# A change to a kernel

A Trainium2 kernel in raw Bass. Each change is traced through the code before it is run; then its result is given, and at the end why.

## The inputs

From the reference program:

~~~python
D_MODEL = 1024
BATCH = 1
SEQ = 128
DEPTH = 2
DEC_BATCH = 1
DEC_SEQ = 512
PAST_LEN = 128
GRID_W = 64
EPS = 1e-6
ROPE_THETA = 10000.0
CHUNK = 128
Q_BLOCK = 128
ATT_HEAD_DIM = 64
ATT_WIDTH = D_MODEL // 2
ATT_HEADS = ATT_WIDTH // ATT_HEAD_DIM
ATT_KV_HEADS = ATT_HEADS // 4
ATT_KV_WIDTH = ATT_KV_HEADS * ATT_HEAD_DIM
SSD_WIDTH = D_MODEL // 2
SSD_HEAD_DIM = 64
SSD_HEADS = SSD_WIDTH // SSD_HEAD_DIM
SSD_GROUPS = 2
SSD_STATE = 64
SSD_CONV = 5
SSD_XBC = SSD_WIDTH + 2 * SSD_GROUPS * SSD_STATE
L0_IN = ATT_WIDTH + 2 * ATT_KV_WIDTH + SSD_WIDTH + SSD_XBC + 2 * SSD_HEADS
RET_HEADS = 4
RET_QK_WIDTH = D_MODEL
RET_V_WIDTH = 2 * D_MODEL
RET_DK = RET_QK_WIDTH // RET_HEADS
RET_DV = RET_V_WIDTH // RET_HEADS
L1_IN = 2 * RET_QK_WIDTH + 2 * RET_V_WIDTH
D_FF = -(-8 * D_MODEL // (3 * 256)) * 256
kernel_name = "hybrid_ssd_gqa_retention_diffusion_step"
F32 = jnp.float32
~~~

The reference program's inputs, by name, type and shape:

~~~text
x_prompt: float32 [1, 128, 1024]
x_sample: float32 [1, 512, 1024]
c: float32 [1, 1024]
cache_k0: float32 [1, 128, 2, 64]
cache_v0: float32 [1, 128, 2, 64]
state_ssd0: float32 [1, 2, 8, 64, 64]
state_ret1: float32 [1, 2, 4, 256, 512]
c_ctx: float32 [1024]
l0_w_ada: float32 [1024, 6144]
l0_b_ada: float32 [6144]
l0_norm_mix: float32 [1024]
l0_norm_ffn: float32 [1024]
l0_w_in: float32 [1024, 2064]
l0_w_out: float32 [1024, 1024]
l0_q_gain: float32 [64]
l0_k_gain: float32 [64]
l0_conv_w: float32 [5, 768]
l0_conv_b: float32 [768]
l0_dt_bias: float32 [2, 8]
l0_a_log: float32 [2, 8]
l0_d_skip: float32 [8]
l0_ssd_gain: float32 [512]
l0_w_gate: float32 [1024, 2816]
l0_w_up: float32 [1024, 2816]
l0_w_down: float32 [2816, 1024]
l1_w_ada: float32 [1024, 6144]
l1_b_ada: float32 [6144]
l1_norm_mix: float32 [1024]
l1_norm_ffn: float32 [1024]
l1_w_in: float32 [1024, 6144]
l1_w_out: float32 [2048, 1024]
l1_decay: float32 [2, 4]
l1_ret_gain: float32 [2048]
l1_w_gate: float32 [1024, 2816]
l1_w_up: float32 [1024, 2816]
l1_w_down: float32 [2816, 1024]
final_norm: float32 [1024]
~~~

## The kernel

This version passes the check below. Parts that the changes do not touch are left out, as marked.

~~~python
import itertools
import concourse.bass as bass
from concourse import mybir
from contextlib import ExitStack, contextmanager
P = 128
D = 1024
KT = D // P
N_CTX = 128
N_LAT = 512
N = N_CTX + N_LAT
TT = N // P
GRID_W = 64
LT = N_LAT // P
HALF = N // 2
PAST = 128
EPS = 1e-6
HD = 64
NH = 8
NKV = 2
ATT_W = NH * HD
KV_W = NKV * HD
QKV_W = ATT_W + 2 * KV_W
# ... lines 23 to 35 left out
W = 256
SLOT = KT * W
# ... lines 38 to 50 left out
        self.e, self.last = eng, own
# ... lines 52 to 54 left out
    def up(self, name, k=1):
        self.last = name
        return self.told(name, k)
# ... lines 58 to 62 left out
    def next(self, name, k=1):
        self.took[name] = self.took.get(name, 0) + k
        return self.value(name, self.took[name])
# ... lines 66 to 85 left out
SIGNALS = {
# ... lines 87 to 89 left out
    "first_in0 first_in1 first_in2 first_in3 first_in4 first_in5 first_in6 first_in7": "a panel of the first modulation",
# ... lines 91 to 97 left out
    "ada_used row_in ada_turned mod_read gain_ready": "a panel multiplied, its rows (layer 1: its sums by partition) in SBUF, turned to columns; columns read; gains made",
    "sq_done stat mean root": "squares of all tiles but the last added, then those of the last made; sums over partitions (on TensorE), their mean, its root",
    "rinv rb": "1/rms of each token, on every partition",
    "normed h_hi h_ready": "a tile normed and scaled, its high part, its low part",
    "x_T x_T_read pads": "x turned, copied; the zeros around the convolved rows, then those of the spread log decays",
# ... lines 103 to 114 left out
    "c2_ready s0_ready fill_ready": "C on both halves, identity and masks; the cached states in place; the selectors' rows filled",
# ... lines 116 to 125 left out
    "qk_in rope_done v_half v_made kp_made kw_ready": "q and k off the banks, rotated; v made over half of the features; a tile of v (layer 0: of the first projection) made; the prompt's k turned, decayed",
# ... lines 127 to 147 left out
def trunk_kernel(nc, I, O):
# ... lines 149 to 152 left out
    with ctx:
# ... lines 154 to 162 left out
        squares = sb("squares", [P, 4, P])
        ident, upto, onward, ones = (squares[:, n, :] for n in range(4))
        b_ada = sb("b_ada", [P, 2, 48])
        vec = sb("vec", [P, N_ROWS])
        scond = sb("scond", [P, KT, 32])
        mod = [sb(f"mod{l}", [P, 48, 2]) for l in range(2)]
        ada_row = sb("ada_row", [P, W])
        fold = sb("fold", [P, 2])
# ... lines 171 to 178 left out
        h32 = sb("h32", [P, N])
        ada_sum = [tbuf[:, i, 0:2 * W].rearrange("p (c n) -> p c n", c=2) for i in range(2)]
        nbuf = (tbuf[:, 0, :], tbuf[:, 1, :], h32, sq)
# ... lines 182 to 192 left out
        dt_t = [h32[:, i * TT * DTS:(i + 1) * TT * DTS].rearrange("p (t c) -> p t c", c=DTS) for i in range(4)]
        dtT = sq[0:DTS, :]
        y_buf = (h32[:, :], sq[:, :])
# ... lines 196 to 223 left out
        qkv = sb("qkv", [P, TT, QKV_W])
        sb.at = h_at
        first_raw = [sb(f"first_raw{s}", [P, SLOT]) for s in range(5)]
        first_slots = ada_raw + first_raw + [raw[1]]
# ... lines 228 to 273 left out
        yg_hi, yg_lo = sb("yg_hi", [P, VT, N], f32r), sb("yg_lo", [P, VT, N], f32r)
        yg_end = sb.at
        yR = qk
        v_low = sb("v_low", [P, LT, DV], f32r)
        ret_end = sb.at
        sb.at = yg_at
        S0_high, qk_high = sb("S0_high", [P, 2, 2, DV], f32r), sb("qk_high", [P, 4, N], f32r)
        sc_high = [sb("sc_high0", [P, N_LAT], f32r)]
        assert sb.at <= yg_end
        sb.at = scratch_at
        qg_high = sb("qg_high", [P, 2, N_LAT], f32r)
        sb.at = tbuf_at
        q_low = sb("q_low", [P, 2, N], f32r)
        sc_high.append(sb("sc_high1", [P, N_LAT], f32r))
        sb.at = ret_end
        sb.at = phase_at
        gq = sb("gq", [P, 6, 2, N], f32r)
        t_hi, t_lo = sb("t_hi", [P, KT, N], f32r), sb("t_lo", [P, KT, N], f32r)
        silu2, c2, gu2, z2 = sb("silu2", [P, N]), sb("c2", [P, N]), sb("gu2", [P, N]), sb("z2", [P, 2, HALF])
        sb.at = phase_at + 2 * 2 * 4 * N
        h_full = sb("h_full", [P, KT, N])
        sb.at = tbuf_at
        sums = sb("sums", [P, 3, 4 * P])
        sb.at = scratch_at
        sum4 = sb("sum4", [P, 4 * P])
        sb.at = h_at
        x_gain = sb("x_gain", [P, KT, N])
        sb.at = phase_at
        y_out = sb("y_out", [P, TT, D])
        acc = ctx.enter_context(nc.psum_tensor("acc", [P, 4, 512], f32))
        mix = ctx.enter_context(nc.psum_tensor("mix", [P, 4, 512], f32))
        accf, mixf = (t[:, :, :].rearrange("p a b -> p (a b)") for t in (acc, mix))
# ... lines 306 to 311 stand in the diff
        V_BANKS = [acc[:, t, :] for t in range(4)] + [mix[:, 3, :]]
        S = {name: ctx.enter_context(nc.semaphore(name)) for names in SIGNALS for name in names.split()}
        block = ctx.enter_context(nc.Block())
        SEGS = [(0, slice(0, N_CTX), slice(0, N_CTX), 0),
                (0, slice(N_CTX, HALF), slice(N_CTX, HALF), 1),
                (1, slice(0, HALF), slice(HALF, N), 1)]
        PARTS = [(slice(0, N_CTX), 0), (slice(N_CTX, N), 1)]
        tok = lambda t: slice(t * P, (t + 1) * P)
        pad = lambda t: slice(0, P) if t == 0 else slice(4 + t * P, 4 + (t + 1) * P)
        LAT = slice(4 + P, 4 + P + N_LAT)
        four = lambda a: a.rearrange("p (h n) -> p h n", h=4)
        R_of = lambda t: R_all[:, t, :]
        X_ORDER, R_ORDER = (1, 4, 2, 3, 0), (1, 4, 0, 2, 3)
        chunks = [(t, g) for t in range(TT) for g in range(2)]
        e_of = lambda u, d: four(nbuf[(2 * u + d) % 4][:, 0:4 * P])
        LOCAL = mix[:, 0, :]
        ecums = lambda s: [("ecum", t, g) for t in X_ORDER[2 * s:2 * s + 2] for g in range(2)]
        expos = lambda u: [("expo", u, d) for d in range(2)]
        RING = ecums(0) + expos(0) + ecums(1) + [e for u in range(1, 2 * TT) for e in expos(u)]
        ring_at = {e: k for k, e in enumerate(RING)}
        made_at = lambda kind, k: sum(e[0] == kind for e in RING[:k + 1])
        ADA_SLOTS = (ada_raw[0], raw[0], raw[1])
        ADA_DVE, ADA_PE = range(8, 12), range(12, ADA_JOBS)
        ring_slot = lambda n: (n - 8) % 3
        pair = lambda r: acc[:, 2 * r:2 * r + 2, 0:HALF]
        halves = lambda t: t.rearrange("p (b n) -> p b n", b=2)
        pairs = [(t, i) for t in range(1, TT) for i in range(4)]
        NP = len(pairs)
        turned = lambda p: 2 + 3 * p
        q0, k0 = ada_raw[1][:, 0:4 * P], ada_raw[1][:, 4 * P:5 * P]
        nmax0 = ada_raw[1][:, 5 * P:5 * P + NH]
        probs0, pT0 = attT[:, 2:4, P:N], attT[:, 0:2, P:N]
# ... lines 344 to 367 left out
        def _(eng):
# ... lines 369 to 372 left out
            def load(dst, src, name):
                k = dst.shape[1]
                for a, b in ((0, k // 2), (k // 2, k)):
                    eng.dma_start(dst[:, a:b, :], src[:, a:b, :]).then_inc(S[name], sp.up(name, 16))
# ... lines 377 to 382 left out
            def panel(src, cols=W):
                s = slot()
                k = src.shape[1]
                load(raw[s][:, 0:k * cols].rearrange("p (k n) -> p k n", n=cols), src, f"raw_in{s}")
# ... lines 387 to 392 left out
            def first_panel(n):
                dst = first_slots[n][:, :].rearrange("p (k n) -> p k n", n=W)
                load(dst, kpn(I["l0_w_ada"])[:, :, n * W:(n + 1) * W], f"first_in{n}")
            def ada_panel(w, n):
                s = ada[0] % 2
                ada[0] += 1
                if sp.due("ada_used", 2):
                    eng.wait_ge(S["ada_used"], sp.now("ada_used", 2))
                load(ada_raw[s][:, :].rearrange("p (k n) -> p k n", n=W), kpn(w)[:, :, bass.ds(n, W)], f"ada_in{s}")
            ins = eng.dma_start(squares[:, :, :], I["squares"].rearrange("n p m -> p n m"))
# ... lines 403 to 408 left out
            for i, n in enumerate(FIRST_JOBS):
# ... lines 410 to 412 left out
            sp.skip("ada_used", 8)
            eng.wait_ge(S["ada_used"], 8)
# ... lines 415 to 418 left out
            def aside(dst, src, slow=False):
                eng.dma_start(dst, src, allow_slow_non_contiguous=slow).then_inc(S["l0_in"], sp.up("l0_in", 16))
# ... lines 421 to 439 left out
            for k, src in enumerate((qkv[:, 0, ATT_W:ATT_W + KV_W], qkv[:, 0, ATT_W + KV_W:QKV_W])):
                eng.dma_start(O[2 + k][0].rearrange("t h d -> t (h d)"), src).then_inc(S["kv_out"], sp.up("kv_out", 16))
            eng.wait_ge(S[sp.last], sp.ended())
            eng.sem_inc(S["kv_gone"], sp.told("kv_gone"))
            for n in ADA_PE:
                k = ring_slot(n)
                if n >= ADA_PE[3]:
                    eng.wait_ge(S["ada_used"], n - 2)
                elif k:
                    eng.wait_ge(S[f"w_lo{k - 1}"], 4)
                else:
                    eng.wait_ge(S["ada_used"], ADA_PE[0] - 1)
                dst = ADA_SLOTS[k][:, :].rearrange("p (k n) -> p k n", n=W)
                load(dst, kpn(w_ada)[:, :, n * W:n * W + W], f"raw_in{k - 1}" if k else "ada_in0")
            sp.skip("ada_used", len(ADA_PE))
            for j in range(2):
                s = slot()
                eng.wait_ge(S["ada_used"], ADA_JOBS - 2 + j)
                dst = raw[s][:, :].rearrange("p (i n) -> p i n", n=2 * W)
                for g in range(2):
                    src = I["l0_w_out"][g * 4 * HD:(g + 1) * 4 * HD, j * 2 * W:(j + 1) * 2 * W]
                    ins = eng.dma_start(dst[HD * g:HD * g + HD, :, :], src.rearrange("(i d) n -> d i n", d=HD))
# ... lines 462 to 469 left out
            def ffn(l):
                gate, up, down = (I[f"l{l}_w_{n}"] for n in ("gate", "up", "down"))
                for m, (f0, nf) in enumerate(CHUNKS):
                    per = {"w_lo0": 1, "w_lo1": 1, "raw_in0": 32, "raw_in1": 32}
                    if l == 0:
                        per |= {"ada_used": 2, "ada_in0": 32, "ada_in1": 32}
# ... lines 476 to 489 left out
            def fast_ffn():
                gate, up, down = (I[f"l1_w_{n}"] for n in ("gate", "up", "down"))
                for f0, plain, fast in FAST_CHUNKS:
                    for f in range(f0, f0 + plain):
                        gate_up(gate, up, f * P)
                    for f in range(f0 + plain, f0 + plain + fast):
                        s = slot()
                        for a, w in ((0, up), (SLOT // 2, gate)):
                            dst = raw[s][:, a:a + SLOT // 2].rearrange("p (k n) -> p k n", n=P)
                            ins = eng.dma_start(dst, kpn(w)[:, :, f * P:(f + 1) * P])
# ... lines 500 to 518 left out
            for n in range(2 * TT):
# ... lines 520 to 522 left out
                dst = O[0][0, :, cols] if t == 0 else O[1][0, (t - 1) * P:t * P, cols]
                eng.dma_start(dst, y_out[:, t, cols]).then_inc(S["out"], sp.up("out", 16))
# ... lines 525 to 528 left out
        def _(eng):
            pe = Line(eng, "pe")
            job, tile = [0], [1]
            mm = eng.matmul
# ... lines 533 to 543 left out
            def tile_a(s, xh, xl, kts, col, cols=W, came=None, at=None):
                r = next_tile()
                for k in range(kts):
                    if came == "h_ready":
                        eng.wait_ge(S["h_hi"], pe.next("h_hi"))
                    for n, (w, x) in enumerate(((w_hi[s], xh), (w_lo[s], xh), (w_hi[s], xl))):
# ... lines 550 to 554 left out
                        for b in range(2):
                            last = mm(acc[:, 2 * r + b, 0:HALF], w[:, k * cols + col:k * cols + col + P],
# ... lines 557 to 559 left out
            def first_pair(s):
                r = [next_tile() for _ in range(2)]
                for k in range(KT):
                    for name, products in (("h_hi", ((w_hi[s], h_hi), (w_lo[s], h_hi))), ("h_ready", ((w_hi[s], h_lo),))):
                        eng.wait_ge(S[name], pe.next(name))
                        for c in range(2):
                            for w, x in products:
                                for b in range(2):
                                    last = mm(acc[:, 2 * r[c] + b, 0:HALF], w[:, k * W + c * P:k * W + (c + 1) * P],
                                              x[:, k, b * HALF:(b + 1) * HALF],
                                              start=(k == 0 and w is w_hi[s] and x is h_hi), stop=(k == KT - 1 and x is h_lo))
                            if k == KT - 1 and name == "h_ready":
                                last.then_inc(S[f"acc_ready{r[c]}"], pe.up(f"acc_ready{r[c]}"))
            def first_five(s):
                for k in range(KT):
                    for name, products in (("h_hi", ((h_hi, w_hi[s]), (h_hi, w_lo[s]))), ("h_ready", ((h_lo, w_hi[s]),))):
                        eng.wait_ge(S[name], pe.next(name))
                        for t in range(TT):
                            for x, w in products:
                                last = mm(FIRST[t], x[:, k, tok(t)], w[:, k * W:(k + 1) * W],
                                          start=(k == 0 and x is h_hi and w is w_hi[s]), stop=(k == KT - 1 and x is h_lo))
                            if k == KT - 1 and name == "h_ready":
                                last.then_inc(S["v_made"], pe.up("v_made"))
            def tile_b(s, t):
                r = next_tile()
                for k in range(KT):
                    for n, (x, w) in enumerate(((h_hi, w_hi[s]), (h_hi, w_lo[s]), (h_lo, w_hi[s]))):
                        last = mm(acc[:, 2 * r, 0:W], x[:, k, tok(t)], w[:, k * W:(k + 1) * W],
                                  start=(k == 0 and n == 0), stop=(k == KT - 1 and n == 2))
                last.then_inc(S[f"acc_ready{r}"], pe.up(f"acc_ready{r}"))
            def ada_turn(l, n):
                eng.wait_ge(S["row_in"], pe.next("row_in"))
                for c in range(2):
                    first = l == 0 and n < 8
# ... lines 594 to 599 stand in the diff
                    for c in range(2):
                        last = eng.transpose(mix[:, b_, (2 * b + c) * P:(2 * b + c + 1) * P], ada_sum[b_][:, c, b * P:(b + 1) * P], ident[:, :])
                last.then_inc(S["ada_turned"], pe.up("ada_turned"))
            def ada_job(l, n, pending=None, first=False):
                if pending is not None:
                    ada_turn(l, pending)
                if first:
                    w = first_slots[n]
                    eng.wait_ge(S[f"first_in{n}"], 32)
                elif l == 0 and n >= 8:
                    k = ring_slot(n)
                    w = ADA_SLOTS[k]
                    if k:
                        eng.wait_ge(S[f"raw_in{k - 1}"], 32 * (4 + (n - ADA_PE[0]) // 3 + 1))
                    else:
                        eng.wait_ge(S["ada_in0"], pe.next("ada_in0", 32))
                for turn in range(KT // 4):
                    for q in range(4):
                        k = turn * 4 + q
                        last = mm(ROWS[32 * q:32 * q + 32, :], scond[:, k, :], w[:, k * W:(k + 1) * W],
                                  start=(turn == 0), stop=(turn == KT // 4 - 1))
                last.then_inc(S["ada_used"], pe.up("ada_used"))
            def warm(n):
                for _ in range(n):
                    mm(mix[:, 3, :], ident, squares[:, :, :].rearrange("p a b -> p (a b)"), start=True, stop=True)
            def rms_sum(warmed=0, counted=False):
                for n, part in enumerate((sq_sum, sq)):
                    if n:
                        warm(warmed)
                    eng.wait_ge(S["sq_done"], pe.now("sq_done", 1 - n) if counted else pe.next("sq_done"))
                    for t in range(TT):
                        last = mm(mixf[:, t:t + 1], part[:, tok(t)], ones[:, 0:1], start=(n == t == 0), stop=(n == 1 and t == TT - 1))
                last.then_inc(S["stat"], pe.up("stat"))
            def rms_back():
                eng.wait_ge(S["rinv"], pe.next("rinv"))
                for t in range(TT):
                    last = eng.transpose(mixf[:, 512 + t * P:512 + (t + 1) * P],
                                         stt[:, 4, t:t + 1].broadcast_to([P, P]), ident[:, :])
                last.then_inc(S["rb"], pe.up("rb"))
            def rms(counted=False):
                rms_sum(1, counted)
                warm(1)
                rms_back()
                warm(3)
            eng.wait_ge(S["squares_in"], 16)
            eng.wait_ge(S["setup_in"], 12 * 16)
            eng.transpose(mix[:, 0, 0:96], stg_a[:, :], ident[0:96, 0:96])
            ins = eng.transpose(mix[:, 0, 96:96 + N_ROWS], stg_b[:, :], ident[0:N_ROWS, 0:N_ROWS])
            ins.then_inc(S["small_made"], pe.up("small_made"))
            eng.wait_ge(S["x_in"], pe.next("x_in", 32))
            for n in range(2 * TT):
                t, half = divmod(n, 2)
                if pe.due("x_T_read", 2):
                    eng.wait_ge(S["x_T_read"], pe.now("x_T_read", 2))
                for k in range(4):
                    last = eng.transpose(acc[:, n % 2, k * P:(k + 1) * P],
                                         x_stage[:, t, (half * 4 + k) * P:(half * 4 + k + 1) * P], ident[:, :])
                last.then_inc(S["x_T"], pe.up("x_T"))
# ... lines 658 to 674 stand in the diff
            def prompt(step):
                if step == "turn":
                    eng.wait_ge(S["new_kv"], 1)
                    for i in range(4):
                        eng.transpose(mix[:, 1, of0(i)], qkv[:, 0, of0(i)], ident[:, :])
                    last = eng.transpose(mix[:, 2, 0:P], qkv[:, 0, ATT_W:ATT_W + KV_W], ident[:, :])
                    last.then_inc(S["qT_made"], pe.up("qT_made"))
                if step == "scores":
                    eng.wait_ge(S["qT_by_act"], 1)
                    for i in range(4):
                        for g in range(2):
                            half = slice(HD * g, HD * g + HD)
                            last = mm(mix[:, 2 + g, of0(i)], q0[half, of0(i)], k0[half, :], start=True, stop=True)
                            if i == 3:
                                last.then_inc(S["scores"], pe.up("scores"))
                if step == "turn probs":
                    eng.wait_ge(S["dt_in"], pe.next("dt_in"))
                    eng.wait_ge(S["exp_done"], 2)
                    for g in range(2):
                        for i in range(4):
                            last = eng.transpose(mix[:, g, of0(i)], probs0[:, g, of0(i)], ident[:, :])
                        last.then_inc(S["pT_made"], pe.up("pT_made"))
                if step == "values":
                    eng.wait_ge(S["pT_by_act"], 2)
                    for i in range(4):
                        for g in range(2):
                            half = slice(HD * g, HD * g + HD)
                            last = mm(mix[half, 2, of0(i)], qkv[:, 0, ATT_W + KV_W + HD * g:ATT_W + KV_W + HD * g + HD],
                                      pT0[:, g, of0(i)], start=True, stop=True)
                    last.then_inc(S["att_made"], pe.up("att_made"))
            eng.wait_ge(S["x_T_read"], pe.now("x_T_read"))
            pe.skip("ada_in0", 32 * 2)
            PROMPT_AT = {(5, 0): "turn", (5, 1): "scores", (6, 1): "turn probs", (7, 0): "values"}
            ADA_PLACES = [(1, 2), (2, 0), (2, 4), (3, 1)]
            for j in range(8):
# ... lines 710 to 713 left out
                for t in range(TT if j < 3 else 2):
# ... lines 715 to 724 left out
                    if j == 6 and t == 0:
                        eng.wait_ge(S["dt_rows"], pe.next("dt_rows"))
                        for t_ in range(TT):
                            last = mm(mix[:, 0, t_ * DTS:(t_ + 1) * DTS], dtT[:, tok(t_)], ident[0:DTS, 0:DTS], start=True, stop=True)
                        last.then_inc(S["dt_turned"], pe.up("dt_turned"))
                if j == 5:
                    eng.wait_ge(S["dtw_lo"], pe.next("dtw_lo"))
                    r = next_tile()
                    for k in range(KT):
                        for m, (w, x) in enumerate(((dtw_hi, h_hi), (dtw_hi, h_lo), (dtw_lo, h_hi))):
                            for b in range(2):
                                last = mm(acc[0:DTS, 2 * r + b, 0:HALF], w[:, k, :], x[:, k, b * HALF:(b + 1) * HALF],
# ... lines 737 to 742 left out
            for t in range(1, TT):
                eng.transpose(mixf[:, t * P:(t + 1) * P], qkv[:, t, ATT_W:ATT_W + KV_W], ident[:, :])
            eng.transpose(mixf[:, N:N + PAST], kc[:, :], ident[:, :]).then_inc(S["kT_made"], pe.up("kT_made"))
            for t in range(1, TT):
                for j in range(4):
                    last = eng.transpose(acc[:, t % 4, j * P:(j + 1) * P], qkv[:, t, j * P:(j + 1) * P], ident[:, :])
# ... lines 749 to 753 left out
            def scores_of(p):
                t, i = pairs[p]
                for g in range(2):
                    if p:
                        eng.wait_ge(S["exp_done"], 2 + 2 * p - 1 + g)
                    for at, n, from_ in [(0, 512, P), (512, P, N)]:
                        last = mm(mixf[:, 1024 * g + at:1024 * g + at + n], q_of(g, p), kT[HD * g:HD * g + HD, from_:from_ + n],
# ... lines 761 to 763 left out
            def att_of(p):
# ... lines 765 to 769 left out
                for m in range(TT):
                    for g in range(2):
                        cols = slice(HD * g, HD * g + HD)
                        v = qkv[:, m + 1, ATT_W + KV_W:QKV_W] if m < LT else vc[:, :]
                        last = mm(acc[cols, 3, i * P:(i + 1) * P], v[:, cols], pT[:, g, m * P:(m + 1) * P],
# ... lines 775 to 777 left out
            def turn_of(p):
# ... lines 779 to 783 left out
                for g in range(2):
                    for m in range(4):
                        last = eng.transpose(acc[:, g, m * P:(m + 1) * P], probs[:, p % 2, g, m * P:(m + 1) * P], ident[:, :])
                    last.then_inc(S["pT_made"], pe.up("pT_made"))
                for g in range(2):
                    last = eng.transpose(acc[:, 2, g * P:(g + 1) * P], probs[:, p % 2, g, 4 * P:], ident[:, :])
# ... lines 790 to 800 left out
            for t in range(TT):
                for d, tri in enumerate((upto, onward)):
                    last = mm(accf[:, tok(t)], a_rep[:, t, d, :], tri[:, :], start=(d == 0), stop=(d == 1))
            last.then_inc(S["cumT_made"], pe.up("cumT_made"))
            for d, tri in enumerate((onward, upto)):
                last = mm(mix[:, 0, d * TT * NH:(d + 1) * TT * NH], tri[:, :], a_tok[:, :, d * NH:(d + 1) * NH], start=True, stop=True)
            last.then_inc(S["small_made"], pe.up("small_made"))
            eng.wait_ge(S["conv_ready"], pe.next("conv_ready"))
            for t in range(TT):
                last = eng.transpose(mixf[:, 512 + t * P:512 + (t + 1) * P], conv[:, ST, pad(t)], ident[:, :])
            last.then_inc(S["bt_made"], pe.up("bt_made"))
            for n, t in enumerate(X_ORDER):
                if n >= 2:
                    eng.wait_ge(S["xt_read"], n - 1)
                for j in range(ST):
                    last = eng.transpose(acc[:, 2 + n % 2, j * P:(j + 1) * P], conv[:, j, pad(t)], ident[:, :])
                last.then_inc(S["xt_made"], pe.up("xt_made"))
            def c_dot_b(t, banks):
                for g in range(2):
                    B, C = (conv[HD * g:HD * g + HD, ST + m, pad(t)] for m in range(2))
                    last = mm(banks[g], B, C, start=True, stop=True)
# ... lines 822 to 827 left out
            ada_next = lambda: (lambda n: ada_job(0, n, n - 1 if n > ADA_PE[0] else None))(next(jobs))
            ada_next()
            eng.wait_ge(S["c2_ready"], 1)
            def ring(k):
# ... lines 832 to 835 left out
                if kind == "ecum":
                    eng.wait_ge(S["r_ready"], R_ORDER.index(t) + 1)
                    ins = mm(out, sel_wide[:, g, :], R_of(t), start=True, stop=True)
                else:
                    (t, g), d = chunks[t], g
                    eng.wait_ge(S["r_ready"], R_ORDER.index(t) + 1)
                    mm(out, L_all[:, 2 * d + g, tok(t)], R_of(t), start=True, stop=False)
                    ins = mm(out, ident_r[:, :], mask_r[:, d, :].unsqueeze(1).broadcast_to([P, 4, P]), start=False, stop=True)
                ins.then_inc(S["arg_made"], pe.up("arg_made"))
            def local_states(s):
# ... lines 846 to 848 left out
                for g in range(2):
                    for d in range(2):
                        t = 0 if s == 4 else (s, TT - s)[d]
                        last = mm(LOCAL[HD * d:HD * d + HD, g * 4 * HD:(g + 1) * 4 * HD], b_tok[:, t, g * HD:(g + 1) * HD],
                                  xw[:, (s - 1) % 2, d, g * 4 * HD:(g + 1) * 4 * HD], start=True, stop=True)
                last.then_inc(S["loc_made"], pe.up("loc_made"))
            def outputs(u):
# ... lines 856 to 867 left out
                for j in (2 * g, 2 * g + 1):
                    out = [mix[HD * b:HD * b + HD, 1 + t % 2, j * P:(j + 1) * P] for b in range(2)]
                    col = [slice((2 * j + b) * HD, (2 * j + b + 1) * HD) for b in range(2)]
                    for d in range(2):
                        for b in range(2):
                            last = mm(out[b], xd[d][:, t, col[b]], e_of(u, d)[:, 2 * (j % 2) + b, :],
                                      start=(d == 0), stop=(d == 1 and t == 0))
                    if t:
                        for b in range(2):
                            last = mm(out[b], S_all[:, t - 1, col[b]], four(ecum[:, t - 1, g, :])[:, 2 * (j % 2) + b, :],
                                      start=False, stop=True)
                last.then_inc(S["y_made"], pe.up("y_made"))
            def sums_over_features(t):
# ... lines 881 to 884 left out
                for i in range(4):
                    for g in range(2):
                        u = NH * t + 2 * i + g
                        last = mm(mix[HD * g:HD * g + HD, 0, i * P:(i + 1) * P], rrec[:, u:u + 1].broadcast_to([P, HD]), ident[:, :],
# ... lines 889 to 928 left out
            ada_turn(0, ADA_JOBS - 1)
# ... lines 930 to 940 left out
            def ffn(l):
                rms(counted=l == 1)
                def gate_up(f, s_, first, m):
                    s = next_job()
                    if first == 0:
# ... lines 946 to 951 left out
                for m, (f0, nf) in enumerate(CHUNKS):
                    per = {"w_lo0": 1, "w_lo1": 1, "acc_free0": 2, "acc_free1": 2, "acc_ready0": 2, "acc_ready1": 2}
                    if l == 0:
                        per |= {"row_in": 2, "ada_turned": 2}
# ... lines 956 to 969 left out
            def fast_ffn():
# ... lines 971 to 979 left out
                def product(out, w, x, first):
                    (wh, wl), (xh, xl, ks, cols) = factors[w], tokens[x]
                    for k in range(4):
                        for n, (a, b) in enumerate(((wh, xh), (wl, xh), (wh, xl))):
                            last = mm(out, a[:, k * P:(k + 1) * P], b[:, ks.start + k, cols], start=first and k == n == 0,
# ... lines 985 to 991 left out
                def down_two(s, nf, cols, last_pair):
                    r = [next_tile() for _ in range(2)]
                    for d, ks in ((0, range(nf - 1)), (1, range(nf - 2)), (0, range(nf - 1, nf)), (1, range(nf - 2, nf))):
                        if d and ks[0] == 0:
                            eng.wait_ge(S["bank_by_dve"], dve_at[last_pair, "C21"])
                        for k in ks:
                            if d == 0:
                                eng.wait_ge(S["gu_ready"], pe.next("gu_ready"))
                            for n, (w, x) in enumerate(((w_hi[s], 0), (w_lo[s], 0), (w_hi[s], 1))):
                                for b in range(2):
                                    last = mm(acc[:, 2 * r[d] + b, 0:HALF], w[:, k * cols + d * P:k * cols + (d + 1) * P],
# ... lines 1003 to 1034 left out
                for f0, plain, fast in FAST_CHUNKS:
                    nf = plain + fast
                    for f in range(plain):
                        s = next_job()
                        if f == 0:
                            first_pair(s)
                            for b in range(2):
                                mm(YB[b], ident, squares[:, :, :].rearrange("p a b -> p (a b)")[:, 0:HALF], start=True, stop=True)
# ... lines 1043 to 1073 left out
            def out_two(s):
                r = []
                for d, ks in ((0, range(VT - 1)), (1, range(VT - 2)), (0, range(VT - 1, VT)), (1, range(VT - 2, VT))):
                    if ks[0] == 0:
                        r.append(next_tile())
                    for k in ks:
                        if d == 0:
                            eng.wait_ge(S["yg_ready"], pe.next("yg_ready"))
                        for n, (w, x) in enumerate(((w_hi[s], yg_hi), (w_lo[s], yg_hi), (w_hi[s], yg_lo))):
                            for b in range(2):
                                last = mm(acc[:, 2 * r[d] + b, 0:HALF], w[:, k * 2 * W + d * P:k * 2 * W + (d + 1) * P],
# ... lines 1085 to 1087 left out
            for head in range(RH):
# ... lines 1089 to 1092 left out
                for j in range(2):
                    s = next_job()
                    for t in range(TT):
                        if j == 0 and t in (0, 2):
                            eng.wait_ge(S[f"acc_free{t // 2}"], pe.now(f"acc_free{t // 2}"))
                        for k in range(KT // 2):
                            x, cols = j * KT // 2 + k, slice(k * DV, (k + 1) * DV)
                            for n, (a, w) in enumerate(((h_hi, w_hi[s]), (h_hi, w_lo[s]), (h_lo, w_hi[s]))):
                                last = mm(V_BANKS[t], a[:, x, tok(t)], w[:, cols],
# ... lines 1102 to 1104 left out
                    if j == 0:
                        last.then_inc(S["v_half"], pe.up("v_half"))
                        eng.wait_ge(S["rope_done"], pe.next("rope_done"))
                        for k in range(2):
                            last = eng.transpose(mix[:, 0, k * P:(k + 1) * P], qk[:, 2 + k, 0:P], ident[:, :])
# ... lines 1110 to 1112 left out
                def score(J):
                    n = N_LAT if J < LT else N_CTX
                    i0, j0 = (N_CTX, (J + 1) * P) if J < LT else (0, 0)
                    for k in range(2):
                        for m, (a, x) in enumerate(products((qk_high[:, 2 + k, j0:j0 + P], k_low[:, 2 + k, j0:j0 + P]),
                                                            (qk_high[:, k, i0:i0 + n], q_low[:, k, i0:i0 + n]))):
                            last = mm(mix[:, 1 + J % 2, 0:n], a, x, start=(k == 0 and m == 0), stop=(k == 1 and m == 2))
                    last.then_inc(S["score_made"], pe.up("score_made"))
                def states(b):
                    eng.wait_ge(S["qg_ready"], pe.next("qg_ready"))
                    for v in range(VT):
                        for k in range(2):
                            cols = slice(v * P, (v + 1) * P)
                            for m, (a, x) in enumerate(products((S0_high[:, b, k, cols], S0_low[:, b, k, cols]),
                                                                (qg_high[:, k, :], qg_low[:, k, :]))):
                                last = mm(acc[:, v, :], a, x, start=(b == 0 and k == 0 and m == 0), stop=(b == 1 and k == 1 and m == 2))
# ... lines 1129 to 1134 left out
                for J in range(LT + 1):
# ... lines 1136 to 1138 left out
                    for v in range(VT):
                        cols = slice(v * P, (v + 1) * P)
                        if J < LT:
                            for a, x in products((v_high[:, J, cols], v_low[:, J, cols]), (sc_high[J % 2][:, :], sc_low[:, J % 2, :])):
                                last = mm(acc[:, v, :], a, x, start=False, stop=False)
                        else:
                            last = mm(mix[:, 0, cols], v_p[:, cols], sc_p[:, :], start=True, stop=True)
# ... lines 1146 to 1148 left out
                def final_state(n):
# ... lines 1150 to 1152 left out
                    ins = mm(mix[:, 1 + n % 2, :], kw[:, b, k * P:(k + 1) * P], v_p[:, :], start=True, stop=True)
# ... lines 1154 to 1168 left out
                for c in range(2):
                    tile_a(s, h_hi, h_lo, KT, c * P)
                for j in range(2):
                    s = next_job()
                    if j == 0:
                        out_two(s)
                    for c in range(2 * (j == 0), 4):
                        tile_a(s, yg_hi, yg_lo, VT, c * P, 2 * W)
                if head == RH - 1:
                    pe.skip("sq_done", 2)
            fast_ffn()
            for n in range(2 * TT):
                half, t = divmod(n, TT)
                if n == 3:
                    rms_sum()
                    for r in range(2):
                        eng.wait_ge(S[f"acc_free{r}"], pe.now(f"acc_free{r}"))
                if t == 0:
                    eng.wait_ge(S["xg_ready"], pe.next("xg_ready", KT // 2))
                if n >= len(OUT_BANKS):
                    b = n - len(OUT_BANKS)
                    eng.wait_ge(S[COPIER[b]], copied(b))
                for k in range(4):
                    last = eng.transpose(out_bank(n)[:, k * P:(k + 1) * P], x_gain[:, half * 4 + k, tok(t)], ident[:, :])
                last.then_inc(S["out_T"], pe.up("out_T"))
        @block.scalar
        def _(eng):
            ac = Line(eng, "act")
            act = eng.activation
            job, tile = [0], [1]
            def split_hi():
                s = job[0] % 2
# ... lines 1201 to 1209 stand in the diff
                eng.wait_ge(S[f"acc_ready{r}"], ac.next(f"acc_ready{r}"))
                return r
            def pass_tiles(n):
                for _ in range(n - 1):
                    ac.skip(f"acc_ready{tile[0] % 2}")
                    tile[0] += 1
                tile_of()
            def root(n=TT):
                eng.wait_ge(S["mean"], ac.next("mean"))
                act(stt[:, 1, 0:n], stt[:, 0, 0:n], ACT.Sqrt).then_inc(S["root"], ac.up("root"))
            def modulate(l, m):
                for k in range(KT):
                    eng.wait_ge(S["normed"], ac.next("normed"))
                    for cols, c in PARTS:
                        ins = act(h_hi[:, k, cols], nbuf[k % 4][:, cols], ACT.Identity, bias=mod[l][:, SH[m] + k, c:c + 1])
                    ins.then_inc(S["h_hi"], ac.up("h_hi"))
            def small(dst, src):
                eng.dma_start(dst, src).then_inc(S["setup_in"], ac.up("setup_in", 16))
            rows = lambda a, n=P: a.rearrange("(r c) -> r c", c=n)
            for l in range(2):
                small(stg_a[48 * l:48 * l + 48, :], rows(I[f"l{l}_b_ada"]))
                small(stg_b[NM[l]:NM[l] + KT, :], rows(I[f"l{l}_norm_mix"]))
                small(stg_b[NF[l]:NF[l] + KT, :], rows(I[f"l{l}_norm_ffn"]))
            small(stg_b[FIN:FIN + KT, :], rows(I["final_norm"]))
            small(stg_b[COND:COND + KT, :], rows(I["c_ctx"]))
            small(stg_b[COND + KT:COND + 2 * KT, :], I["c"][0, :].rearrange("(r c) -> r c", c=P))
            small(stg_b[CONV_B:CONV_B + XBC_T, :], rows(I["l0_conv_b"]))
            small(stg_b[SSD_G:SSD_G + ST, :], rows(I["l0_ssd_gain"]))
            small(stg_b[CONV_W:CONV_W + TAPS * XBC_T, :], I["l0_conv_w"].rearrange("k (t c) -> (k t) c", c=P))
            eng.wait_ge(S["v_step"], ac.next("v_step"))
            act(scond[:, :, 0:2].rearrange("p k c -> p c k"),
                       vec[:, COND:COND + 2 * KT].rearrange("p (c k) -> p c k", c=2), ACT.Silu).then_inc(S["cond"], ac.up("cond"))
# ... lines 1242 to 1250 left out
            ac.skip("ada_used", len(ADA_DVE))
            for j in range(8):
# ... lines 1253 to 1255 left out
                if j < 3:
                    for t in range(TT):
# ... lines 1258 to 1261 left out
                        dst, src = qkv[:, t, j * W:(j + 1) * W], FIRST[t] if j == 0 else acc[:, 2 * r, 0:W]
                        if j < 2:
                            dst = qkv[:, t, 0:ATT_W].rearrange("p (i g d) -> p i g d", g=2, d=HD)[:, :, j, :]
                            src = src.rearrange("p (i d) -> p i d", d=HD)
                        act(dst, src, ACT.Copy).then_inc(S["act"], ac.up("act"))
# ... lines 1267 to 1272 left out
                else:
                    for c in range(2):
# ... lines 1275 to 1278 left out
                        if j < 6:
                            for b, src, dst, _ in SEGS:
                                o = 2 if dst.start == 0 else 6
                                ins = act(xpad[:, i, dst.start + o:dst.stop + o], acc[:, 2 * r + b, src], ACT.Copy)
# ... lines 1283 to 1448 left out
            def ffn(l):
# ... lines 1450 to 1453 left out
                for f0, nf in CHUNKS:
# ... lines 1455 to 1469 left out
                    for j in range(4):
# ... lines 1471 to 1473 left out
                        if l == 1 and f0 == CHUNKS[-1][0]:
                            if j == 2:
                                act(ada_row[:, 0:1], ones[:, 0:1], ACT.Sqrt)
# ... lines 1477 to 1480 left out
            def fast_ffn():
# ... lines 1482 to 1491 left out
                def high_of(name, src, i, product):
                    if i:
                        eng.wait_ge(S["part_made"], part_at[i - 1, product])
                    act(high[name], src, ACT.Copy).then_inc(S["op_hi"], ac.up("op_hi"))
# ... lines 1496 to 1529 left out
                for f0, plain, fast in FAST_CHUNKS:
# ... lines 1531 to 1582 left out
                    for j in range(panels):
# ... lines 1584 to 1599 left out
                        if final:
                            per = KT // panels
                            if j == panels - 1:
                                act(ada_row[:, 0:1], ones[:, 0:1], ACT.Sqrt)
# ... lines 1604 to 1615 left out
            for head in range(RH):
# ... lines 1617 to 1666 left out
                def y_high(v):
                    eng.wait_ge(S["z32_ready"], ac.next("z32_ready"))
                    act(yg_hi[:, v, :], h32[:, :], ACT.Copy).then_inc(S["yg_hi"], ac.up("yg_hi"))
# ... lines 1670 to 1703 left out
        def _(eng):
# ... lines 1705 to 1722 left out
            def square_in(src, place, signal="sq_done"):
                if place == "last":
                    tt(sq[:, :], src, src, ALU.mult).then_inc(S[signal], v.up(signal))
                elif place == "first":
                    tt(sq_sum[:, :], src, src, ALU.mult).then_inc(S["dve"], v.up("dve"))
                    eng.wait_ge(S[v.last], v.ended())
                else:
                    tt(sq[:, :], src, src, ALU.mult).then_inc(S["dve"], v.up("dve"))
# ... lines 1731 to 1736 left out
            place = lambda k, n: "first" if k == 0 else "last" if k == n - 1 else "between"
# ... lines 1738 to 1796 left out
            def into_x(l, m, d, squares=True, signal="sq_done", final=False):
                if squares and d == KT - 1 and signal == "sq_done":
                    summed()
                r = tile_of()
                for b, src, dst, c in SEGS:
                    ins = st3(xT[:, d, dst], acc[:, 2 * r + b, src], mod[l][:, GA[m] + d, c:c + 1], xT[:, d, dst], ALU.mult, ALU.add)
# ... lines 1803 to 1808 left out
                if squares:
                    square_in(xT[:, d, :], place(d, KT), signal)
            ada_slot = [0]
            def ada_products(ks=range(KT)):
# ... lines 1813 to 1815 left out
                for k in ks:
                    if k:
                        eng.wait_ge(S[v.last], v.ended())
                    for c in range(2):
                        w = ada_raw[s][:, k * W:(k + 1) * W]
                        if k == 0:
                            ins = ts(ada_sum[s][:, c, :], w, scond[:, k, c:c + 1], None, ALU.mult)
                        else:
                            ins = st3(ada_sum[s][:, c, :], w, scond[:, k, c:c + 1], ada_sum[s][:, c, :], ALU.mult, ALU.add)
# ... lines 1825 to 1829 left out
                eng.sem_inc(S["ada_used"], v.told("ada_used"))
                eng.sem_inc(S["row_in"], v.told("row_in"))
            def ada_over_partitions(l, n, b_):
                eng.wait_ge(S["ada_turned"], v.next("ada_turned"))
# ... lines 1834 to 1839 left out
            folded = ident[:, :].rearrange("p (q c) -> p c q", q=4)[:, 0:2, :]
            eng.tensor_reduce(fold[:, :], folded, X, ALU.add)
            eng.memset(scond[:, :, 2:32], 0.0).then_inc(S["no_cond"], v.up("no_cond"))
# ... lines 1843 to 1852 left out
            def mods_of_first(a):
                eng.wait_ge(S["ada_turned"], v.next("ada_turned", 4))
                ins = tt(mod[0][:, a:a + 8, :], first_mods(a), b_ada[:, 0, a:a + 8].unsqueeze(2).broadcast_to([P, 8, 2]), ALU.add)
# ... lines 1856 to 1869 left out
            eng.tensor_reduce(sel4[:, :], ident[:, :].rearrange("p (x h) -> p h x", h=4), X, ALU.add)
            parts_of = [stt[:, 1 + q // 2, 4 * (q % 2):4 * (q % 2) + 4] for q in range(4)]
            for q in range(4):
                ins = eng.tensor_reduce(parts_of[q], ident[:, 32 * q:32 * q + 16].rearrange("p (s x) -> p s x", x=4), X, ALU.add)
# ... lines 1874 to 1880 left out
            def norm_and_turn(t):
                x = heads(qkv[:, t, 0:N])
# ... lines 1883 to 1903 left out
            for j in range(8):
# ... lines 1905 to 1913 left out
                if j == 2:
                    eng.wait_ge(S["qkv_in"], v.next("qkv_in", 2))
                    for t in range(TT):
                        tt(sq[:, :], qkv[:, t, 0:N], qkv[:, t, 0:N], ALU.mult).then_inc(S["dve"], v.up("dve"))
# ... lines 1918 to 2021 left out
            for rows in (slice(32, 64), slice(96, 128)):
                ins = tt(cumx[rows, :], accf[rows, 0:N], cumx[rows, :].bitcast(f32), ALU.subtract)
# ... lines 2024 to 2115 left out
            eng.wait_ge(S["ada_turned"], v.next("ada_turned", len(ADA_PE)))
# ... lines 2117 to 2121 left out
            for j in range(ST):
# ... lines 2123 to 2125 left out
                into_x(0, 0, j, squares=False)
            split_lo()
            rms_to_inverse(SSD_W, before=lambda: [into_x(0, 0, d, squares=False) for d in (ST, ST + 1)])
            into_x(0, 0, ST + 2, squares=False)
            into_x(0, 0, ST + 3, squares=False)
# ... lines 2131 to 2149 left out
            def ffn(l):
                rms(D, split_lo)
                modulate(l, 1)
                for m, (f0, nf) in enumerate(CHUNKS):
                    per = {"acc_ready0": 2, "acc_ready1": 2, "acc_free1": 2, "silu_ready": 2, "gu32_ready": 2, "gu_hi": 2,
                           "gu_ready": 2, "w_hi0": 1, "w_hi1": 1, "w_lo0": 1, "w_lo1": 1, "dve": 2}
                    if l == 0:
                        per |= {"dve": 2 + 2 * KT + 2, "ada_in0": 32, "ada_in1": 32, "ada_turned": 2, "row_in": 2, "ada_used": 2}
# ... lines 2158 to 2183 left out
                    for j in range(4):
                        if l == 0 and m < 2 and j == 0:
                            ada_products()
                        for c in range(2):
                            into_x(l, 1, 2 * j + c, squares=f0 == CHUNKS[-1][0], final=l == 1 and f0 == CHUNKS[-1][0])
# ... lines 2189 to 2194 left out
            def fast_ffn():
# ... lines 2196 to 2205 left out
                first, second = ([t[:, b * HALF:(b + 1) * HALF] for t in (silu2, c2, gu2)] for b in range(2))
                def low_of(name, src):
                    eng.wait_ge(S["op_hi"], v.next("op_hi"))
                    hi, lo = parts[name]
                    tt(lo, src, hi.bitcast(f32), ALU.subtract).then_inc(S["op_lo"], v.up("op_lo"))
# ... lines 2211 to 2241 left out
                def c21(i, f):
                    eng.wait_ge(S["part_made"], part_at[i, "P4"])
                    silu, c, gu = first
# ... lines 2245 to 2275 left out
                for f0, plain, fast in FAST_CHUNKS:
# ... lines 2277 to 2330 left out
                    for j in range(panels):
# ... lines 2332 to 2336 left out
                        for c in range(cols // P):
# ... lines 2338 to 2343 left out
                            into_x(1, 1, j * (cols // P) + c, squares=final, final=final)
# ... lines 2345 to 2366 left out
            for head in range(RH):
# ... lines 2368 to 2384 left out
                for m in range(2):
                    a, b = qk[:, 2 * m, N_CTX:], qk[:, 2 * m + 1, N_CTX:]
                    r = [tbuf[:, 0, 0:N_LAT], tbuf[:, 1, 0:N_LAT], h32[:, 0:N_LAT], sq[:, 0:N_LAT]]
# ... lines 2388 to 2395 left out
                ins = tt(strip[:, (LT - 1) * P:LT * P], strip[:, (LT - 1) * P:LT * P], ident[:, :], ALU.add)
                ins.then_inc(S["dve"], v.up("dve"))
                eng.wait_ge(S[v.last], v.ended())
                def low(dst, a, high, name):
                    tt(dst, a, high.bitcast(f32), ALU.subtract).then_inc(S[name], v.up(name))
# ... lines 2401 to 2473 left out
                for n in range(VT):
                    eng.wait_ge(S["g_in"], v.next("g_in"))
                    tt(h32[:, :], tbuf[:, n % 2, :], yR[:, n, :], ALU.mult).then_inc(S["z32_ready"], v.up("z32_ready"))
                    eng.wait_ge(S[v.last], v.ended())
                    eng.wait_ge(S["yg_hi"], v.next("yg_hi"))
                    ins = tt(yg_lo[:, n, :], h32[:, :], yg_hi[:, n, :].bitcast(f32), ALU.subtract)
# ... lines 2480 to 2484 left out
                for j in range(2):
                    for c in range(4):
                        into_x(1, 0, 4 * j + c, squares=head == RH - 1)
# ... lines 2488 to 2499 left out
        def _(eng):
# ... lines 2501 to 2517 left out
            eng.tensor_copy(ident_r[:, :], ident[:, :])
# ... lines 2519 to 2532 left out
            for dst, src in ([(cosR[:, :], I["rope_ret"][0]), (sinR[:, :], I["rope_ret"][1]), (pcol[:, :], I["places"])]
                             + [(ramp[:, b, :], I["ramps"][b, :].partition_broadcast(P)) for b in range(2)]):
                eng.dma_start(dst, src).then_inc(S["l1_in"], po.up("l1_in", 16))
# ... lines 2536 to 2570 left out
def _constants():
    import numpy as np
    i = np.arange(P)
    squares = np.stack([np.eye(P), i[:, None] <= i[None, :], i[:, None] >= i[None, :], np.ones((P, P))])
# ... lines 2575 to 2587 left out
    return {"squares": f(squares), "rope_att": f(att), "rope_ret": f(ret), "offsets": f(offsets),
# ... lines 2589 to 2605 left out
~~~

## The check

Each version is built for the chip and then run in the instruction-level simulator with its race detector on. The run must end, and the outputs must be finite and agree with the reference within bounds. A version can fail by a data race, a semaphore race, a deadlock, NaN or inf, wrong values, a read of memory that it has not written, or a refusal by the build. The simulator fills memory that was never written with NaN and refuses most reads of bytes that still belong to an earlier tile.

## Change 1, to the kernel above

~~~diff
--- before.py
+++ after.py
@@ -306,6 +306,7 @@
         ADA = mix[:, 3, 256:256 + 192].rearrange("p (l j c) -> p l j c", l=2, c=2)
         rB = mixf[:, 512:512 + N]
         ROWS = mix[:, 3, 0:W]
+        FIRST_ROWS = [(ROWS, ada_row), (acc[:, 0, 0:W], h32[:, 0:W])]
         FIRST_JOBS = (4, 5, 6, 7, 0, 1, 2, 3)
         first_mods = lambda a: acc[:, 2 + (a == 0), 0:16].rearrange("p (j c) -> p j c", c=2)
         FIRST = [acc[:, 0, 0:W], acc[:, 1, 0:W], acc[:, 3, 0:W], mix[:, 0, 0:W], mix[:, 3, 0:W]]
@@ -594,6 +595,13 @@
                     out = first_mods(8 * (n >= 4))[:, n % 4 * 2 + c, :] if first else ADA[:, l, n * 2 + c, :]
                     last = mm(out, ada_row[:, c * P:(c + 1) * P], fold[:, :], start=True, stop=True)
                 last.then_inc(S["ada_turned"], pe.up("ada_turned"))
+            def first_turn(i):
+                eng.wait_ge(S["row_in"], pe.next("row_in"))
+                n = FIRST_JOBS[i]
+                for c in range(2):
+                    out = first_mods(8 * (n >= 4))[:, n % 4 * 2 + c, :]
+                    last = mm(out, FIRST_ROWS[i % 2][1][:, c * P:(c + 1) * P], fold[:, :], start=True, stop=True)
+                last.then_inc(S["ada_turned"], pe.up("ada_turned"))
             def ada_add(b_):
                 eng.wait_ge(S["row_in"], pe.next("row_in"))
                 for b in range(2):
@@ -658,17 +666,22 @@
             eng.wait_ge(S["cond"], pe.next("cond"))
             eng.wait_ge(S["no_cond"], pe.next("no_cond"))
             eng.wait_ge(S["x_T_read"], 2 * TT)
-            fill = lambda cols: mm(acc[:, 0, 0:cols], ident, squares[:, :, :].rearrange("p a b -> p (a b)")[:, 0:cols], start=True, stop=True)
+            fill = lambda cols: mm(acc[:, 1, 0:cols], ident, squares[:, :, :].rearrange("p a b -> p (a b)")[:, 0:cols], start=True, stop=True)
             for i, n in enumerate(FIRST_JOBS):
+                rows = FIRST_ROWS[i % 2][0]
+                eng.wait_ge(S[f"first_in{n}"], 32)
+                for k in range(KT):
+                    q = k % 4
+                    last = mm(rows[32 * q:32 * q + 32, :], scond[:, k, :], first_slots[n][:, k * W:(k + 1) * W], start=k < 4, stop=k >= 4)
+                last.then_inc(S["ada_used"], pe.up("ada_used"))
                 if i:
-                    fill(2 * P)
-                ada_job(0, n, FIRST_JOBS[i - 1] if i else None, first=True)
+                    first_turn(i - 1)
                 if i == 5:
                     rms_sum()
                 if i == 6:
                     rms_back()
             fill(2 * P)
-            ada_turn(0, FIRST_JOBS[-1])
+            first_turn(KT - 1)
             for _ in range(2):
                 fill(4 * P)
             eng.wait_ge(S["mod_read"], pe.next("mod_read"))
@@ -1201,9 +1214,15 @@
                 job[0] += 1
                 eng.wait_ge(S[f"raw_in{s}"], ac.next(f"raw_in{s}", 32))
                 act(w_hi[s][:, :], raw[s][:, :], ACT.Copy).then_inc(S[f"w_hi{s}"], ac.up(f"w_hi{s}"))
+            first_rows = [0]
             def ada_rows():
                 eng.wait_ge(S["ada_used"], ac.next("ada_used"))
-                act(ada_row[:, :], ROWS, ACT.Copy).then_inc(S["row_in"], ac.up("row_in"))
+                n = first_rows[0]
+                first_rows[0] += 1
+                if n >= 2 and n < KT:
+                    eng.wait_ge(S["ada_turned"], n - 1)
+                src, dst = FIRST_ROWS[n % 2] if n < KT else (ROWS, ada_row)
+                act(dst[:, 0:W], src, ACT.Copy).then_inc(S["row_in"], ac.up("row_in"))
             def tile_of():
                 r = tile[0] % 2
                 tile[0] += 1
~~~

### Trace

1. The hunks in order.
 - Hunk 1 adds `FIRST_ROWS`: even jobs use `ROWS` (mix bank 3, columns 0:256) and `ada_row`; odd jobs use `acc[:, 0, 0:W]` (acc bank 0) and `h32[:, 0:W]`.
 - Hunk 2 adds `first_turn(i)` on TensorE. It takes `row_in`, reads the job's row buffer, writes `first_mods` (acc bank 2 or 3) and raises `ada_turned`.
 - Hunk 3 moves `fill` from acc bank 0 to acc bank 1, drops the fill inside the loop, inlines the eight matmuls per job, and puts the turn of job i-1 after the matmuls of job i.
 - Hunk 4 adds a counter to `ada_rows` on ScalarE, a wait on `ada_turned` for calls 2 to 7, and the alternating source and destination.

2. Matmul flags of one job. With KT=8, k=0..3 gives q=0..3 with `start=k < 4` true. k=4..7 gives q=0..3 again with `start` false and `stop=k >= 4` true. The replaced loop was `start=(turn == 0)` with k = turn*4 + q, which is the same sequence. Each q writes partitions 32q to 32q+31. The Trainium skill (PSUM) states that a start clears the bits of the bank only on the quadrants written, so the four interleaved groups of a bank do not disturb one another. The stationary operand is 32 columns of `scond` and the moving one is 256 fp32 columns, inside one bank. Row `acc[32q.., 0, 0:W]` is 1 KiB of a 2 KiB bank. The flags are right.

3. Can matmuls of job i overwrite rows that ScalarE still reads? Job 0 goes to mix 3, then job 1 to acc 0, with no wait for `row_in` between them, on different banks. Then `first_turn(0)` waits `row_in` 1, so ScalarE's copy out of mix 3 has completed. Job 2 writes mix 3 after that on the same queue. In the middle, job 5 writes acc 0, last read by copy 3. `first_turn(3)` in iteration 4 waited `row_in` 4. At the end, job 7 writes acc 0 after `first_turn(5)` in iteration 6 waited `row_in` 6, which covers copy 5. Closed.

4. Can ScalarE overwrite a row buffer before TensorE has read it? Call n writes buffer n%2 and follows `eng.wait_ge(S["ada_turned"], n - 1)` for n = 2..7. Call 2 needs 1, the turn of job 0, which read `ada_row`. Call 5 needs 4, the turn of job 3, which read `h32`. Call 7 needs 6, the turn of job 5. Calls 0 and 1 have no earlier row to protect. Only TensorE raises `ada_turned` in the printed lines, from the last matmul of a turn, and matmuls complete in program order, so a value names exactly one turn. No other increment can meet the wait.

5. Does the new order deadlock? TensorE at iteration i raises `ada_used` to i+1, then waits `row_in` i. Call i-1 needs `ada_used` i (given one iteration earlier) and `ada_turned` i-2 (given by turn i-3 in iteration i-2). So every turn can proceed. `rms_sum()` at i=5 now has `ada_used` 6 and `ada_turned` 5 before it, and `rms_back()` at i=6 has 7 and 6. The old loop had turn i-1 and job i before those calls too, so both had the same counts. If ScalarE's call for job 6 stands ahead of `root`, its requirement `ada_used` 7 and `ada_turned` 5 is met before `rms_back`. DVE's `mods_of_first` takes four turns, and the fourth comes at i=4. Where `root` stands among the `ada_rows` calls is left out, but the counts available at TensorE's waits for `row_in` and in `rms_sum` and `rms_back` are no lower than before. Closed.

6. Are the operands of the turn the right ones? `n = FIRST_JOBS[i]`: i=0 gives n=4, output bank 2 column pairs 0 and 1; i=3 gives n=7, pairs 6 and 7; i=4 gives n=0, bank 3; i=7 gives n=3. The buffer is `FIRST_ROWS[i % 2][1]`, and ScalarE's n-th call uses the same parity, since job i's `ada_used` is met by call i. `first_turn(KT - 1)` is i=7, matching `FIRST_JOBS[-1]`. `h32` is `[P, N]` fp32, so `[:, c*P:(c+1)*P]` stays within the 256 written columns. The fp32 stationary matmul with `fold` has the same form as with `ada_row`.

7. The banks of neighbours. `fill` writes acc 1. The last users of acc 1 are the x turns of odd n, whose copies are covered by `eng.wait_ge(S["x_T_read"], 2 * TT)`. That wait also frees acc 0 for job 1. The final `fill(2 * P)` may run while ScalarE copies job 7 out of acc 0. In bank 0 it would have collided, but it is now in bank 1. `rms_sum()` with `warmed=0` writes only mix 0, and `rms_back` writes columns 512 to 1151 of mix, banks 1 and 2. Neither touches mix 3 or acc 0. `first_five` later writes acc 0 as `FIRST[0]`, after the wait for `row_in` 8. DVE's reads of bank 2 happen after four turns, while the following turns go to bank 3; `FIRST[2]` in bank 3 comes after the `mod_read` wait as before. No bank conflict found.

8. Calls of `ada_rows` past the eighth. For n ≥ 8 the source is `ROWS`, the destination `ada_row`, and no extra wait is made. `ada_job(0, n, pending)` turns the pending row before its matmuls, so `ada_used` still implies that the previous row was read. `ada_row` was last read in the first phase by the turn of job 6, before any later job on the same queue. This rests on the first eight calls being the first jobs; the call sites are left out, but `ac.skip("ada_used", len(ADA_DVE))` fits that.

9. Is `h32` free during this phase? `nbuf = (tbuf[:, 0, :], tbuf[:, 1, :], h32, sq)`, so DVE writes all of `h32` for k=2 of the first norm. `rb` is raised at i=6, while `h32` receives job 7's row later. The danger is a norm of tile 2 before turn 7 has read `h32`. ScalarE's `modulate` adds `mod[l][:, SH[m] + k, ...]`, and the shifts come from jobs 0 to 3 through DVE's second `mods_of_first`, which waits `ada_turned` up to 8. If that call stands ahead of the norm loop on DVE's queue, turn 7 has completed before any write to `h32`. The call lines and the norm loop are left out. The low part of each tile needs `h_hi`, hence those shifts, so the call must precede the first low part; a norm running three tiles ahead of it remains possible but is unshown.

10. Earlier users of `h32`. The printed squares go through `sq` and `sq_sum`; the definition of `sq_sum` is left out, and its being a buffer apart from `h32` cannot be confirmed. Five of the first panels lie in `first_raw` from `h_at`: 5 × 8192 = 40,960 bytes, equal to two `[P, 8, 640]` fp32 tiles, so they fill the h pair exactly. `dt_t` and `y_buf` belong to later phases. No printed access to `h32` falls between jobs 1 and 7.

11. Weighing. Both row pairs have their reuse ordered in both directions, bank 0 was cleared of fills, and the semaphore counts line up. The riskiest new access is `h32` against DVE's tile-2 norm, closed in the likely order by the `v.next("ada_turned", 4)` wait of the second `mods_of_first`. A data race there is the main alternative. The forecast is a pass.

Verdict before the run: it passes the check (chance of passing: 74 in 100).

### Result

The version failed with a data race.

~~~text
RaceCondition: Single-core race (core 0)
WRITE(h32_75) without proper synchronization with prior op WRITE(h32_75) which is DVE instruction #42, but this WRITE is only synchronized with DVE instructions through #34.
Prior Instruction I-14471 : DVE TensorScalarPtr out=[dt.float32@h32_75_set:[[640, 128], [1, 128]]] in=[dt.float32@xT_49_set+1280:[[5120, 128], [1, 128]], dt.float32@gain00_66_set+4:[[16, 128], [1, 1]], dt.float32@mix_set+512:[[2048, 128], [1, 128]]] op0=AluOpType.mult reverse0=False op1=AluOpType.mult reverse1=False apply_transpose=False is_tensor_scalar_addr=False is_scalar_tensor_tensor=True is_tensor_tensor_scan=False negate_second_output=False 
Current Instruction I-12511 : ACT Activation wait:S[ada_turned]>=6 out=[dt.float32@h32_75_set:[[640, 128], [1, 256]]] in=[dt.float32@acc_set:[[2048, 128], [1, 256]], 0, 1, 0] func=ActivationFunctionType.Copy  update:S[row_in]++1
~~~

## Trying a fix

Step 9 names the danger: DVE #42, tile 2's norm, writes `h32` before ScalarE's call 7 (`ada_turned` >= 6). Nothing makes that norm wait for turn 7. Odd rows need other storage; job 0's spent panel, `first_slots[4]`, leaves `rms_back` in place.

~~~diff
--- before.py
+++ after.py
@@ -307,5 +307,5 @@
         rB = mixf[:, 512:512 + N]
         ROWS = mix[:, 3, 0:W]
-        FIRST_ROWS = [(ROWS, ada_row), (acc[:, 0, 0:W], h32[:, 0:W])]
+        FIRST_ROWS = [(ROWS, ada_row), (acc[:, 0, 0:W], first_slots[4][:, 0:W])]
         FIRST_JOBS = (4, 5, 6, 7, 0, 1, 2, 3)
         first_mods = lambda a: acc[:, 2 + (a == 0), 0:16].rearrange("p (j c) -> p j c", c=2)
~~~

Call 1 waits for `ada_used` 2, after job 0 has read `first_slots[4]` and its DMA has landed. The norms no longer touch the odd rows, and no space is added. The slot likely overlaps `h_hi`, but writing `h_hi` needs the shifts of jobs 0 to 3, hence all eight turns. The risk is a left-out early user of those bytes, or an ordering between the last turn and `h_hi` that the detector does not follow. Both look unlikely. Chance of passing: 87 in 100.

The patched version passed the check.

The pass bears out the clash on `h32`; the patched version was not run on a chip. The patch cures it and adds no wait: both row pairs and the place of `rms_back` stay, at the price of borrowing a spent panel. "Odd rows need other storage" is too strong: `rms_back()` after `first_turn(KT - 1)` should also order them. "Job 0" is panel 4, but "jobs 0 to 3" are panel numbers. The panel's overlap with `h_hi`, and the wait for the shifts that keeps the first write of `h_hi` after the last turn, rest on left-out lines.

## Why change 1 failed

The deciding rule comes from the Trainium skill (Trainium Architecture — The Big Picture): engines run in parallel and only semaphores order them. A chip could be harmed too: the row could overwrite normed columns 0 to 255, or the norm could destroy the row before turn 7 (not run). The original kernel copied rows only to `ada_row`, which is no norm buffer.

The trace in hindsight. Step 9 found the place but left it open, and step 11 closed it wrongly: "closed in the likely order" assumes that VectorE calls the second `mods_of_first` before norming tile 2. No printed line says so.

Printed lines pointed the other way. `rms_back()` stands at i = 6, ahead of job 7's matmuls. Adding the shift is ScalarE's separate `Identity` with `bias=mod[l][:, SH[m] + k, c:c + 1]`, so norming needs no shifts. `nbuf` has four buffers, so tiles 0 to 2 can be normed before any shift exists. The thing to demand was a wait that holds tile 2's norm until turn 7 has read the row.

Step 10's "No printed access to `h32` falls between jobs 1 and 7" does not settle this either: the norm reached through `nbuf` may run before call 7's copy. The counts of steps 4 and 5 hold, but they order the rows only against TensorE and ScalarE.

To carry over. To carry this further: when a change borrows an existing buffer as scratch, list its other names (here `nbuf[2]`) and require a wait, or a chain of waits, that orders the borrowed write and its last read against each other engine's use, and check the same engine's own uses too; a likely queue order is not one.
